# A change to a kernel

A Trainium2 kernel in raw Bass. Each change is traced through the code before it is run; then its result is given, and at the end why.

## The inputs

From the reference program:

~~~python
D_MODEL = 1024
BATCH = 1
SEQ = 256
DEPTH = 2
DEC_BATCH = 8
DEC_SEQ = 4
PAST_LEN = 1024
PAGE_SIZE = 128
HEAD_DIM = 64
N_HEADS = D_MODEL // HEAD_DIM
H_SB = N_HEADS // 2
H_MOBA = N_HEADS - H_SB
MOBA_BLOCK = 256
MOBA_TOPK = 3
NSA_HQ = N_HEADS
NSA_HKV = 4
NSA_GROUP = NSA_HQ // NSA_HKV
CMP_BLOCK = 32
CMP_STRIDE = 16
CMP_HIDDEN = 256
SLC_BLOCK = 64
SLC_TOPK = 16
WINDOW = 512
D_FF = ((8 * D_MODEL + 3 * 256 - 1) // (3 * 256)) * 256
ROPE_THETA = 10000.0
NORM_EPS = 1e-6
SB_QBLOCK = 128
GATHER_QBLOCK = 16
N_EVEN = (DEPTH + 1) // 2
N_ODD = DEPTH // 2
EVEN_IN = 3 * N_HEADS * HEAD_DIM
ODD_IN = NSA_HQ * HEAD_DIM + 6 * NSA_HKV * HEAD_DIM + 3 * NSA_HQ
NEG_BIG = -1e30
FORCE_SCORE = 1e9
kernel_name = 'hybrid_stickbreak_moba_nsa_step'
_drawn_inputs = setup_inputs
def setup_inputs(seed: int = 0) -> dict:
    key = jax.random.key(seed)
    ks = jax.random.split(key, 24)
    n_pages = PAST_LEN // PAGE_SIZE
    n_pool = (5 * DEC_BATCH * n_pages + 3) // 4
    win_eff = min(WINDOW, PAST_LEN)
    f32 = jnp.float32
    def nrm(k, shape, scale=1.0):
        return jax.random.normal(k, shape, f32) * scale
    def gain(k, shape):
        return 1.0 + 0.02 * jax.random.normal(k, shape, f32)
    page_table = jax.random.permutation(ks[0], n_pool)[:DEC_BATCH * n_pages].reshape(DEC_BATCH, n_pages).astype(jnp.int32)
    return {
        'x_prompt': nrm(ks[1], (BATCH, SEQ, D_MODEL)),
        'x_sample': nrm(ks[2], (DEC_BATCH, DEC_SEQ, D_MODEL)),
        'cache_kv0': nrm(ks[3], (N_EVEN, n_pool, PAGE_SIZE, 2, N_HEADS, HEAD_DIM)),
        'cache_kv1': nrm(ks[4], (N_ODD, n_pool, PAGE_SIZE, 4, NSA_HKV, HEAD_DIM)),
        'state_win': nrm(ks[5], (N_ODD, DEC_BATCH, win_eff, 2, NSA_HKV, HEAD_DIM)),
        'page_table': page_table,
        'g_mix0': gain(ks[6], (N_EVEN, D_MODEL)),
        'w_in0': nrm(ks[7], (N_EVEN, D_MODEL, EVEN_IN), D_MODEL ** -0.5),
        'g_q0': gain(ks[8], (N_EVEN, HEAD_DIM)),
        'g_k0': gain(ks[9], (N_EVEN, HEAD_DIM)),
        'w_out0': nrm(ks[10], (N_EVEN, N_HEADS * HEAD_DIM, D_MODEL), (N_HEADS * HEAD_DIM) ** -0.5),
        'g_mix1': gain(ks[11], (N_ODD, D_MODEL)),
        'w_in1': nrm(ks[12], (N_ODD, D_MODEL, ODD_IN), D_MODEL ** -0.5),
        'g_q1': gain(ks[13], (N_ODD, HEAD_DIM)),
        'g_k1': gain(ks[14], (N_ODD, 3, HEAD_DIM)),
        'cmp_pe': nrm(ks[15], (N_ODD, 2, CMP_BLOCK, HEAD_DIM), 0.1),
        'cmp_w1': nrm(ks[16], (N_ODD, 2, CMP_BLOCK * HEAD_DIM, CMP_HIDDEN), (CMP_BLOCK * HEAD_DIM) ** -0.5),
        'cmp_w2': nrm(ks[17], (N_ODD, 2, CMP_HIDDEN, HEAD_DIM), CMP_HIDDEN ** -0.5),
        'w_out1': nrm(ks[18], (N_ODD, NSA_HQ * HEAD_DIM, D_MODEL), (NSA_HQ * HEAD_DIM) ** -0.5),
        'g_ffn': gain(ks[19], (DEPTH, D_MODEL)),
        'w_gu': nrm(ks[20], (DEPTH, D_MODEL, 2 * D_FF), D_MODEL ** -0.5),
        'w_down': nrm(ks[21], (DEPTH, D_FF, D_MODEL), D_FF ** -0.5),
    }
def setup_inputs(seed=0):
    import zlib
    import numpy as np
    out = dict(_drawn_inputs(seed))
    spreads = {}
    factors = {'g_mix0': 2.722,
     'g_q0': 8.0,
     'g_k0': 5.224,
     'g_mix1': 2.819,
     'g_q1': 8.0,
     'g_k1': 4.141,
     'g_ffn': 2.985,
     'cmp_pe': 4.449}
    for name, (base, spread) in spreads.items():
        noise = np.random.default_rng([zlib.crc32(name.encode()), seed]).standard_normal(out[name].shape)
        drawn = base * np.exp(spread * noise) if base else spread * noise
        out[name] = __import__('jax').numpy.asarray(drawn.astype(out[name].dtype))
    for name, factor in factors.items():
        out[name] = (out[name] * factor).astype(out[name].dtype)
    return out
~~~

## The kernel

This version passes the check below. Parts that the changes do not touch are left out, as marked.

~~~python
from contextlib import ExitStack
import concourse.bass as bass
from concourse import mybir
import numpy as np
F32 = mybir.dt.float32
I32 = mybir.dt.int32
ALU = mybir.AluOpType
ACT = mybir.ActivationFunctionType
AX = mybir.AxisListType.X
P = 128
D = 1024
KD = D // P
TP, NB, NQ = 256, 8, 4
TS = NB * NQ
T = TP + TS
PAST, PAGE = 1024, 128
NPG = PAST // PAGE
HD, NH, NKV = 64, 16, 4
DFF = 2816
FT = DFF // P
# ... lines 21 to 23 left out
KVW = NKV * HD
WIN = 512
NWB = WIN // P
NCS = PAST // 16 - 1
NCP = TP // 16 - 1
CH = 256
# ... lines 30 to 50 left out
    half = HD // 2
# ... lines 52 to 75 left out
    at, off = 0, {}
    for name, a in c.items():
        off[name] = (at, a.shape[1])
        at += a.shape[1]
    return np.ascontiguousarray(np.concatenate(list(c.values()), 1).astype(np.float32)), off
def trunk(nc, off, x_prompt, x_sample, cache_kv0, cache_kv1, state_win, page_table, w_in0, w_out0, w_in1, w_out1,
# ... lines 82 to 84 left out
    with ctx:
        def sb(name, cols, dt=F32, rows=P):
            return ctx.enter_context(nc.sbuf_tensor(name, [rows, cols], dt))
        def sem(name):
            return ctx.enter_context(nc.semaphore(name))
        hT = sb("hT", KD * T)[:].rearrange("p (k t) -> p k t", t=T)
        xT = sb("xT", KD * T)[:].rearrange("p (k t) -> p k t", t=T)
        oT = xT
# ... lines 93 to 99 stand in the diff
        big = sb("big", 2 * 8 * 512)
        KT = big[:].rearrange("p (b i n) -> p b i n", b=2, i=8)
# ... lines 102 to 104 left out
        R = sb("rows", 4 * RW)[:].rearrange("p (r n) -> p r n", r=4)
        pq = sb("pq", 2944)
        qb0 = pq[:, 0:2048].rearrange("p (b i c) -> p b i c", b=NB, i=8)
# ... lines 108 to 115 stand in the diff
        vcp = sb("vcp", KVW)
        w2 = sb("w2", 4 * HD)[:].rearrange("p (k h n) -> p k h n", k=2, h=2)
        ct = sb("ct", sum(n for _, n in off.values()))
        gc = sb("gc", 4 * KD)
        gr = sb("gr", 6 * HD)
        pec = sb("pec", 32)
# ... lines 122 to 128 stand in the diff
        gp = sb("gp", NH * 6)[:].rearrange("p (h n) -> p h n", h=NH)
        gs = sb("gs", 12)[:].rearrange("p (g n) -> p g n", g=4)
        st = sb("st", 96)
        osm = sb("osm", 2 * HD)[:].rearrange("p (b n) -> p b n", b=2)
        ps = [ctx.enter_context(nc.psum_tensor(f"ps{i}", [P, 512], F32)) for i in range(8)]
        def C(name, a=0, b=None, rows=P):
            o, n = off[name]
            return ct[0:rows, o + a:o + (n if b is None else b)]
        zero = C("causal", P, P + 1)
        ident = C("ident")
        def rep(ap, axis, n):
            a = ap.unsqueeze(axis)
# ... lines 141 to 147 stand in the diff
        n_ps = [sem(f"meansq{i}") for i in range(4)]
        n_rc = [sem(f"recip{i}") for i in range(4)]
        n_rs = [sem(f"rstd{i}") for i in range(4)]
        n_x = [sem(f"normed{i}") for i in range(4)]
        L2 = range(2)
        in_p, in_e, in_q = ([sem(f"{n}{i}") for i in L2] for n in ("in_done", "in_kept", "in_sample_kept"))
        q_rc, q_rs, q_d = [sem(f"qk_recip{i}") for i in L2], [sem(f"qk_rstd{i}") for i in L2], [sem(f"roped{i}") for i in L2]
        t_p, t_e = [sem(f"qk_turned{i}") for i in L2], [sem(f"qk_kept{i}") for i in L2]
        a_s, a_g, a_m = [sem(f"pscores{i}") for i in L2], sem("psigmoids"), [sem(f"pmax{i}") for i in L2]
        a_e, a_w, a_t = [sem(f"pexp{i}") for i in L2], [sem(f"pweights{i}") for i in L2], [sem(f"pturned{i}") for i in L2]
        a_te, a_pv, a_oe = [sem(f"pkept{i}") for i in L2], [sem(f"pvdone{i}") for i in L2], [sem(f"pokept{i}") for i in L2]
        qb_z, qb_d = [sem(f"qb_zero{i}") for i in L2], [sem(f"qb_ready{i}") for i in L2]
        k_p, k_a, k_d = ([sem(f"{n}{i}") for i in range(3)] for n in ("k_turned", "k_kept_act", "k_kept_dve"))
        k_s, k_n = [sem(f"dscores{i}") for i in L2], [sem(f"dnew{i}") for i in L2]
        r_sg, r_ps = sem("dsigmoids"), [sem(f"scores_read{i}") for i in L2]
        r_m, r_e = [sem(f"dmax{i}") for i in L2], [sem(f"dexp{i}") for i in L2]
        r_w, r_t, r_te = [sem(f"dweights{i}") for i in L2], [sem(f"dturned{i}") for i in L2], [sem(f"dkept{i}") for i in L2]
        v_c, v_x = [sem(f"pv_chunk{i}") for i in L2], [sem(f"heads_picked{i}") for i in L2]
        v_t, v_e = [sem(f"o_turned{i}") for i in L2], [sem(f"o_kept{i}") for i in L2]
        i_m, i_e, i_w, i_p = sem("cmp_max"), sem("cmp_exp"), sem("cmp_probs"), sem("importance")
        i_r = sem("importance_read")
        c_b, c_be, c_h, c_he, c_w, c_we = (sem(n) for n in ("cmp_bias", "cmp_bias_kept", "cmp_hidden", "cmp_silu", "cmp_out", "cmp_kept"))
        p_h, p_he, p_w, p_we = (sem(n) for n in ("pcmp_hidden", "pcmp_silu", "pcmp_out", "pcmp_kept"))
        g_s, g_d, g_l, g_p = sem("gates_done"), sem("gates_stored"), sem("gates_rows"), sem("gates_prompt")
        o_p, o_e = [sem(f"out_done{i}") for i in L2], [sem(f"out_added{i}") for i in L2]
# ... lines 173 to 179 stand in the diff
                 [(0, 0, 8, 2), (1, 512, 8, 2), (2, NQ1, 4, 3), (3, NQ1 + 2 * KVW, 4, 4), (4, NQ1 + 4 * KVW, 4, 5)])
        def full_chunks(l, pos):
# ... lines 182 to 184 left out
        w1_h = cmp_w1[0].rearrange("k (i p) n -> p k i n", p=P)
        plan = []
        def slot_view(s, a, b, **kw):
# ... lines 188 to 209 stand in the diff
            plan.append((("w1", k), p_h, 2 * (k + 1)))
        order = [("k1", 0), ("k1", 1)]
# ... lines 212 to 214 left out
            order += [("v1", 2 * g), ("v1", 2 * g + 1)]
        for kind, b in order:
# ... lines 217 to 223 stand in the diff
            s = i % SLOTS
            fill[s] += 16 * n_dmas(e[0])
            place[e[0]], landed[e[0]] = s, fill[s]
        def take(eng, *name):
            s = place[name]
            eng.wait_ge(s_slot[s], landed[name])
            return ring[:, s, :]
# ... lines 231 to 245 stand in the diff
                                             max_val=cache_kv0.shape[1] - 1), 1)
# ... lines 247 to 257 stand in the diff
                    sp.wait_ge(freed, value)
# ... lines 259 to 295 left out
                for dst, src in jobs:
                    if isinstance(src, tuple):
                        c, b, pg, part = src
                        src = c[page(b, pg), :, part, :].rearrange("g s n -> (g s) n")
                    sp.dma_start(dst, src).then_inc(s_slot[s], 16)
        @block.tensor
        def _(pe):
            mm = nc.tensor.matmul
# ... lines 304 to 310 stand in the diff
                        last = turn(ps[2 * t + j][:, i * P:i * P + WT[t]],
                                    proj[0:WT[t], t, (4 * j + i) * P:(4 * j + i + 1) * P], WT[t])
                    last.then_inc(x_t, 1)
            def mean_rows(i):
                pe.wait_ge(n_sq[i], KD)
# ... lines 316 to 351 left out
            def turn_qk(l, lo, hi):
# ... lines 353 to 357 left out
                for i in range(lo, hi):
# ... lines 359 to 362 left out
                    for j, a in enumerate(cols):
                        last = turn(ps[i % 6][:, j * P:j * P + WT[t]], proj[0:WT[t], t, a:a + P], WT[t])
                    last.then_inc(t_p[l], 1)
# ... lines 366 to 373 stand in the diff
                    mm(ps[h % 2][:, P:3 * P], q[:, P:2 * P], k[:, 0:2 * P], start=True, stop=True).then_inc(a_s[0], 1)
                def turn_w(h):
                    pe.wait_ge(a_w[0], h + 1)
# ... lines 377 to 381 left out
                def values(h):
# ... lines 383 to 387 left out
                    mm(o, proj[:, 0, v:v + HD], pair_first(PTp[:, h % 2, 0:384]), start=True, stop=False)
                    mm(o[:, P:2 * P], proj[:, 1, v:v + HD], PTp[:, h % 2, 256:384], start=False, stop=True).then_inc(a_pv[0], 1)
# ... lines 390 to 399 stand in the diff
                return x[:, 0:256]
            def decode_k0():
                pe.wait_ge(qb_d[0], 1)
                for cc in range(17):
                    if cc < 16:
                        src = take(pe, "k0", cc // 2, cc % 2)
# ... lines 406 to 431 left out
            def turn_o(l, i):
                pe.wait_ge(v_x[l], i + 1)
                if i >= 1:
                    pe.wait_ge(v_e[l], i)
# ... lines 436 to 474 stand in the diff
                    for j in range(4):
# ... lines 476 to 481 left out
            def ffn(l):
# ... lines 483 to 498 left out
                for n in range(8):
                    cg, kh = n // 2, n % 2
                    src = take(pe, "down", l, n)[:, 0:11 * 256].rearrange("p (k n) -> p k n", k=11)
                    if cg >= 2 and kh == 0:
                        pe.wait_ge(d_e[l], 2 * (cg - 1))
                    for j in range(2):
                        for k in range(11):
# ... lines 506 to 564 stand in the diff
                    for hf in range(2):
# ... lines 566 to 570 left out
                hv = hidp.rearrange("p j (h n) -> p j h n", h=NKV)
# ... lines 572 to 580 left out
            def prompt1():
                def scores(h):
                    if h >= 2:
                        pe.wait_ge(a_m[1], h - 1)
                    hb, kv = 64 * (h % 2), h // 4
                    q = qT[hb:hb + 64, h // 2, :]
                    A, B = ps[2 * (h % 2)], ps[2 * (h % 2) + 1]
                    for br, bank in ((0, A), (1, B)):
                        k = kT[hb:hb + 64, 4 * br + kv, :]
                        mm(bank[:, 0:P], q[:, 0:P], k[:, 0:P], start=True, stop=True)
                        mm(bank[:, P:3 * P], q[:, P:2 * P], k[:, 0:2 * P], start=True, stop=True)
                    for t in range(2):
                        last = mm(A[:, 384 + t * NCP:384 + (t + 1) * NCP], q[:, t * P:(t + 1) * P], kcp[hb:hb + 64, kv, :],
                                  start=True, stop=True)
                    last.then_inc(a_s[1], 1)
# ... lines 596 to 606 left out
                def values(h):
# ... lines 608 to 614 left out
                    for br in range(2):
                        v = NQ1 + (3 + 2 * br) * KVW + kv * HD
                        mm(o, proj[:, 0, v:v + HD], X[:, br * 384:br * 384 + 256], start=False, stop=False)
                        last = mm(o[:, P:2 * P], proj[:, 1, v:v + HD], X[:, br * 384 + 256:br * 384 + 384], start=False, stop=br == 1)
                    last.then_inc(a_pv[1], 1)
# ... lines 620 to 629 stand in the diff
                if g >= 1:
                    pe.wait_ge(r_ps[1], g)
                for b2 in range(2):
                    b = 2 * g + b2
                    lo = 64 * b2
# ... lines 635 to 665 left out
            def decode_v1(g):
# ... lines 667 to 684 left out
                for b2 in range(2):
# ... lines 686 to 696 left out
                    mm(o, PT1[0:NCS, 14, lo:lo + 64], vc[0:NCS, b, :], start=False, stop=True).then_inc(v_c[1], 1)
# ... lines 698 to 700 left out
            pe.wait_ge(q_d[0], 6)
# ... lines 702 to 715 stand in the diff
            turn_qk(1, 0, 6)
# ... lines 717 to 742 left out
        def _(act):
            f = nc.scalar.activation
            def copy(out, in_):
                return f(out, in_, ACT.Copy)
# ... lines 747 to 855 left out
            def rows0(g):
                act.wait_ge(k_s[0], 64 * (g + 1))
                act.wait_ge(k_n[0], 4 * (g + 1))
                if g:
                    act.wait_ge(r_t[0], 6 * g)
                for row, s in ((0, SC), (1, -SC)):
                    for j in range(2):
                        f(R[:, row, j * 512:(j + 1) * 512], ps[j][:, :], ACT.Sigmoid, scale=s)
                    last = f(R[:, row, PAST:PAST + TS], ps[4][:, 0:32], ACT.Sigmoid, scale=s)
                last.then_inc(r_sg, 1)
                act.wait_ge(r_m[0], g + 1)
                f(R[:, 3, 0:PAST + TS], R[:, 3, 0:PAST + TS], ACT.Exp, scale=SC, bias=st[:, 40:41],
                  accum_out=st[:, 41:42]).then_inc(r_e[0], 1)
            def keep_o(l, i):
                act.wait_ge(v_t[l], i + 1)
                for b2 in range(2):
                    v = ps[4][0:64, P + 64 * b2:P + 64 * b2 + 64].rearrange("p (i e q) -> p i e q", e=2, q=NQ)
                    c = TP + (2 * i + b2) * NQ
                    for e in range(2):
                        last = copy(oT[e * 64:e * 64 + 64, :, c:c + NQ], v[:, :, e, :])
                last.then_inc(v_e[l], 1)
            def keep_p0(g):
# ... lines 878 to 884 stand in the diff
                        last = copy(PT0[0:TS, y, 8, :], v[0:TS, 0, :])
                    last.then_inc(r_te[0], 1)
            def ffn(l):
                act.wait_ge(n_rc[2 * l + 1], 1)
                f(rst, R[:, 3, T:2 * T], ACT.Sqrt).then_inc(n_rs[2 * l + 1], 1)
                for j in range(FT):
                    a = (j % 2) * T
                    act.wait_ge(u_g[l], j + 1)
# ... lines 893 to 920 stand in the diff
                    W, b = R[:, h % 3, :], 24 * (h % 3)
# ... lines 922 to 962 left out
            def keep_p1(g):
                for i in range(4):
# ... lines 965 to 968 left out
                    else:
# ... lines 970 to 976 stand in the diff
            prompt0()
# ... lines 978 to 993 stand in the diff
                last = f(gates[0:WT[t], t, :], proj[0:WT[t], t, N1 - 48:N1], ACT.Sigmoid)
            last.then_inc(g_s, 1)
            for j in range(4):
                act.wait_ge(p_h, j + 1)
                f(hidp[:, j, :], ps[j][:, 0:NKV * NCP], ACT.Silu, bias=cb[:, j:j + 1]).then_inc(p_he, 1)
# ... lines 999 to 1027 left out
        def _(dve):
            v = nc.vector
            chained = [0]
            def link(ins):
                chained[0] += 1
                ins.then_inc(ch, 1)
                dve.wait_ge(ch, chained[0])
# ... lines 1035 to 1163 left out
            def pick(l, i):
                H = (8, NKV)[l]
                dve.wait_ge(v_c[l], (4 * (i + 1), 2 * (i + 1))[l])
                if i >= 2:
                    dve.wait_ge(v_t[l], i - 1)
                A = R[:, 2, 512:512 + H * HD]
                link(tt(A.rearrange("p (h d) -> p h d", h=H), ps[5][:, 0:H * HD].rearrange("p (h d) -> p h d", h=H),
                        rep(C(f"head{l}"), 2, HD), ALU.mult))
                v.reduce_sum(osm[:, i % 2, :], A.rearrange("p (h d) -> p d h", h=H), AX).then_inc(v_x[l], 1)
# ... lines 1173 to 1176 left out
            def ffn(l):
                norm_cols(2 * l + 1)
                for j in range(FT):
                    a = (j % 2) * T
                    dve.wait_ge(u_p[l], j + 1)
                    if j >= 2:
                        dve.wait_ge(u_a[l], j - 1)
# ... lines 1184 to 1228 stand in the diff
                v.tensor_copy(vcp[0:NCP, :], ps[4][0:NCP, 0:KVW]).then_inc(p_we, 1)
                dve.wait_ge(g_s, 1)
# ... lines 1231 to 1256 left out
                def second(h):
                    W, b, parts = views(h)
                    dve.wait_ge(a_e[1], h + 1)
                    link(v.reciprocal(st[:, b + 18:b + 24], st[:, b + 12:b + 18]))
                    link(tt(st[:, b + 18:b + 24], st[:, b + 18:b + 24], gp[:, h, :], ALU.mult))
                    for x, lo, hi, step in parts:
                        last = tt(x, x, rep(st[:, b + 18 + lo:b + 18 + hi:step], 2, x.shape[2]), ALU.mult)
                    last.then_inc(a_w[1], 1)
# ... lines 1265 to 1291 left out
            def rows1(g):
# ... lines 1293 to 1313 left out
                ts(st[:, 56:58], st[:, 48:50], -SC, None, ALU.mult).then_inc(r_m[1], 1)
                dve.wait_ge(r_e[1], g + 1)
                link(v.reciprocal(st[:, 48:50], st[:, 58:60]))
# ... lines 1317 to 1338 stand in the diff
            dve.wait_ge(g_l, 64)
# ... lines 1340 to 1351 left out
        def _(pool):
# ... lines 1353 to 1387 left out
            for p in range(8):
                for e in range(2):
                    h = 2 * (p % 4) + e
# ... lines 1391 to 1396 stand in the diff
            nc.gpsimd.memset(pq[:, 0:1024], 0.0).then_inc(qb_z[1], 1)
# ... lines 1398 to 1438 left out
def kernel(**inputs):
# ... lines 1440 to 1442 left out
    table, off = constants()
# ... lines 1444 to 1451 left out
    args = [nc.dram_tensor("in_" + n, a.shape, mybir.dt.from_np(a.dtype), kind="ExternalInput").ap() for n, a in arrays.items()]
    args += [nc.dram_tensor(f"out_{i}", s, F32, kind="ExternalOutput").ap() for i, s in enumerate(_OUTS)]
    args.append(nc.dram_tensor("gate_scratch", (NB, NH, NQ, 3), F32, kind="Internal").ap())
# ... lines 1455 to 1457 left out
~~~

## The check

Each version is built for the chip and then run in the instruction-level simulator with its race detector on. The run must end, and the outputs must be finite and agree with the reference within bounds. A version can fail by a data race, a semaphore race, a deadlock, NaN or inf, wrong values, a read of memory that it has not written, or a refusal by the build. The simulator fills memory that was never written with NaN and refuses most reads of bytes that still belong to an earlier tile.

## Change 1, to the kernel above

~~~diff
--- before.py
+++ after.py
@@ -93,7 +93,10 @@
         ring = sb("ring", SLOTS * SLOTW)[:].rearrange("p (s n) -> p s n", s=SLOTS)
         proj_t = sb("proj", 3 * N0)
         proj = proj_t[:].rearrange("p (t n) -> p t n", t=3)
-        w1r = proj_t[:, 0:2 * 16 * CH].rearrange("p (k i n) -> p k i n", k=2, i=16)
+        def w1r(k, i):
+            m = 16 * k + i
+            t, c = (m // 8, m % 8) if m < 24 else ((m - 24) // 4, 8 + m % 4)
+            return proj[:, t, c * CH:(c + 1) * CH]
         qT = sb("qT", KD * T)[:].rearrange("p (k t) -> p k t", t=T)
         kT = sb("kT", KD * T)[:].rearrange("p (k t) -> p k t", t=T)
         x2T, sqT = qT, kT
@@ -108,8 +111,9 @@
         PT0 = pq[:, 0:2304].rearrange("p (y c n) -> p y c n", y=2, c=9)
         qb1 = pq[:, 0:1024].rearrange("p (b i c) -> p b i c", b=NB, i=2)
         PT1 = pq[:, 1024:2944].rearrange("p (j n) -> p j n", j=15)
-        hid = pq[:, 1024:1024 + 4 * 252].rearrange("p (j n) -> p j n", j=4)
-        hidp = pq[:, 1024:1024 + 4 * 60].rearrange("p (j n) -> p j n", j=4)
+        pew = pq[:, 2304:2304 + 2 * CH]
+        hid = pq[:, 2304:2304 + 2 * 252].rearrange("p (j n) -> p j n", j=2)
+        hidp = pq[:, 2304:2304 + 4 * 60].rearrange("p (j n) -> p j n", j=4)
         kc = sb("kc", NB * 2 * NCS)[:].rearrange("p (b i n) -> p b i n", b=NB, i=2)
         vc = sb("vc", NB * KVW)[:].rearrange("p (b n) -> p b n", b=NB)
         kcp = sb("kcp", NKV * NCP)[:].rearrange("p (h n) -> p h n", h=NKV)
@@ -122,7 +126,8 @@
         cb = sb("cb", 4)
         rt = sb("rt", 3)
         rst = R[:, 3, 0:T]
-        smp = sb("smp", 2 * P)[:].rearrange("p (b n) -> p b n", b=2)
+        smp_t = sb("smp", 2 * P)
+        smp = smp_t[:].rearrange("p (b n) -> p b n", b=2)
         pages = sb("pages", NB * NPG, I32, 1)
         ss = sb("ss", 3 * 28)[:].rearrange("p (t n) -> p t n", t=3)
         gates = sb("gates", 3 * 48)[:].rearrange("p (t n) -> p t n", t=3)
@@ -141,7 +146,7 @@
             shape = list(a.shape)
             shape[axis] = n
             return a.broadcast_to(shape)
-        s_page, s_x, s_const, s_kv, s_out, s_w1 = (sem(n) for n in ("s_page", "s_x", "s_const", "s_kv", "s_out", "s_w1"))
+        s_page, s_x, s_first, s_const, s_kv, s_out, s_w1 = (sem(n) for n in ("s_page", "s_x", "s_first", "s_const", "s_kv", "s_out", "s_w1"))
         s_slot = [sem(f"s_slot{i}") for i in range(SLOTS)]
         x_t, x_e, y_t, y_e = sem("x_turned"), sem("x_kept"), sem("y_turned"), sem("y_kept")
         n_sq = [sem(f"squares{i}") for i in range(4)]
@@ -173,7 +178,7 @@
         u_p, u_g, u_u, u_a, u_e = ([sem(f"{n}{i}") for i in L2] for n in ("gu_done", "g_scaled", "u_scaled", "silu_done", "act_kept"))
         c_a = sem("pe_times_w1")
         d_p, d_e = [sem(f"down_done{i}") for i in L2], [sem(f"down_added{i}") for i in L2]
-        ch = sem("vector_chain")
+        ch, pch = sem("vector_chain"), sem("pool_chain")
         nin = [[min(512, n - c) for c in range(0, n, 512)] for n in (N0, N1)]
         IN_ORDER = ([1, 3, 0, 2, 4, 5], [0, 1, 2, 3, 5, 4])
         ROPED = ([(1, 512, 8, 0), (3, 1536, 8, 1)],
@@ -188,22 +193,40 @@
             return ring[:, s, a:b]
         for i, n in enumerate(IN_ORDER[0]):
             plan.append((("in", 0, n), in_p[0], 3 * (i + 1)))
+        plan.insert(1, (("late",), None, 0))
         for cc in range(16):
             plan.append((("k0", cc // 2, cc % 2), k_p[0], 8 * (cc + 1)))
-        for cc in range(16):
-            plan.append((("v0", cc // 2, cc % 2), v_c[0], cc + 1))
+            if cc in (2, 3):
+                plan.append((("w1r", cc - 2), None, 0))
+        steps, nc_steps = [], 0
+        for b in range(NB):
+            if b % 4 == 0:
+                steps.append(("turn", b // 4))
+            for half in range(2):
+                steps.append(("v", b, half))
+                if b >= 1:
+                    for _ in range(4):
+                        steps.append(("c", nc_steps))
+                        nc_steps += 1
+            if b % 2 == 1:
+                steps.append(("pick", b // 2))
+                if b >= 3:
+                    steps.append(("back", b // 2 - 1))
+        steps += [("c", n) for n in range(nc_steps, 8 * (NB + 1))]
+        steps.append(("back", 3))
+        for step in steps:
+            if step[0] == "v":
+                plan.append((("v0", step[1], step[2]), v_c[0], 2 * step[1] + step[2] + 1))
+            elif step[0] == "c" and step[1] % 8 == 0 and step[1] // 8 < NB:
+                plan.append((("cmp", step[1] // 8), k_p[1], step[1] + 8))
         def ffn_plan(l):
             for n in range(2):
                 plan.append((("out", l, n), o_p[l], 4 * (n + 1)))
             for n in range(FT // 2):
                 plan.append((("gu", l, n), u_p[l], 2 * (n + 1)))
-                if l == 0 and n == 4:
-                    plan.append((("w1r",), None, 0))
             for n in range(8):
                 plan.append((("down", l, n), d_p[l], n + 1))
         ffn_plan(0)
-        for b in range(NB):
-            plan.append((("cmp", b), k_p[1], 8 * (b + 1)))
         for i, n in enumerate(IN_ORDER[1]):
             plan.append((("in", 1, n), in_p[1], 3 * (i + 1)))
         for k in range(2):
@@ -217,7 +240,7 @@
             plan.append(((kind, b),) + ((k_p[2], 6 * (b + 1)) if kind == "k1" else (v_c[1], b + 1)))
         ffn_plan(1)
         place, landed, fill = {}, {}, [0] * SLOTS
-        ringed = [e for e in plan if e[0] != ("w1r",)]
+        ringed = [e for e in plan if e[2]]
         def n_dmas(name):
             return {"k0": 4, "v0": 4, "gu": 2, "cmp": NPG, "k1": NPG + 1, "v1": NPG + 1}.get(name[0], 1)
         for i, e in enumerate(ringed):
@@ -231,15 +254,18 @@
         block = ctx.enter_context(nc.Block())
         @block.sync
         def _(sp):
-            sp.dma_start(pages[:], page_table.rearrange("b n -> (b n)").unsqueeze(0)).then_inc(s_page, 16)
-            sp.dma_start(ct[:], consts).then_inc(s_const, 16)
+            n_first = off["group"][0]
+            sp.dma_start(ct[:, 0:n_first], consts[:, 0:n_first]).then_inc(s_first, 16)
             for t in range(2):
                 sp.dma_start(proj[:, t, 0:D], x_prompt[0, t * P:(t + 1) * P, :]).then_inc(s_x, 16)
             sp.dma_start(proj[0:TS, 2, 0:D], x_sample.rearrange("b q d -> (b q) d")).then_inc(s_x, 16)
-            sp.dma_start(gc[:], gcol).then_inc(s_const, 16)
-            sp.dma_start(gr[:], grow).then_inc(s_const, 16)
-            sp.dma_start(pec[:], pecol).then_inc(s_const, 16)
-            sp.dma_start(w2[:, :, :, :], cmp_w2[0].rearrange("k (h p) n -> p k h n", p=P)).then_inc(s_const, 16)
+            sp.dma_start(gc[:], gcol).then_inc(s_first, 16)
+            sp.dma_start(pages[:], page_table.rearrange("b n -> (b n)").unsqueeze(0)).then_inc(s_page, 16)
+            def late_constants():
+                sp.dma_start(ct[:, n_first:], consts[:, n_first:]).then_inc(s_const, 16)
+                sp.dma_start(gr[:], grow).then_inc(s_const, 16)
+                sp.dma_start(pec[:], pecol).then_inc(s_const, 16)
+                sp.dma_start(w2[:, :, :, :], cmp_w2[0].rearrange("k (h p) n -> p k h n", p=P)).then_inc(s_const, 16)
             sp.wait_ge(s_page, 16)
             def page(b, pg):
                 return bass.ds(sp.value_load(pages[0:1, b * NPG + pg:b * NPG + pg + 1], min_val=0,
@@ -247,11 +273,21 @@
             i = 0
             for name, _, _ in plan:
                 kind = name[0]
+                if kind == "late":
+                    late_constants()
+                    continue
                 if kind == "w1r":
-                    sp.wait_ge(o_p[0], 1)
-                    sp.wait_ge(s_kv, 48)
-                    sp.dma_start(w1r[:, 0], w1_h[:, 0]).then_inc(s_w1, 16)
-                    sp.dma_start(w1r[:, 1], w1_h[:, 1]).then_inc(s_w1, 16)
+                    if name[1] == 0:
+                        sp.wait_ge(t_p[0], 12)
+                        sp.wait_ge(s_kv, 48)
+                        for t in range(3):
+                            sp.dma_start(proj[:, t, 0:8 * CH].rearrange("p (i n) -> p i n", n=CH),
+                                         w1_h[:, t // 2, 8 * (t % 2):8 * (t % 2) + 8, :]).then_inc(s_w1, 16)
+                    else:
+                        sp.wait_ge(a_pv[0], NH)
+                        for t in range(2):
+                            sp.dma_start(proj[:, t, 8 * CH:12 * CH].rearrange("p (i n) -> p i n", n=CH),
+                                         w1_h[:, 1, 8 + 4 * t:12 + 4 * t, :]).then_inc(s_w1, 16)
                     continue
                 if i >= SLOTS:
                     _, freed, value = ringed[i - SLOTS]
@@ -304,7 +340,7 @@
             def turn(out, in_, rows=P):
                 return nc.tensor.transpose(out, in_, C("ident", 0, rows, rows))
             pe.wait_ge(s_x, 48)
-            pe.wait_ge(s_const, 80)
+            pe.wait_ge(s_first, 32)
             for t in range(3):
                 for j in range(2):
                     for i in range(4):
@@ -366,8 +402,10 @@
                 pe.wait_ge(t_e[l], hi)
             def prompt0():
                 def scores(h):
-                    if h >= 2:
-                        pe.wait_ge(a_w[0], h - 1)
+                    if h >= 10:
+                        pe.wait_ge(a_m[0], h - 9)
+                    elif h >= 2:
+                        pe.wait_ge(a_g, h - 1)
                     hb = 64 * (h % 2)
                     q, k = qT[hb:hb + 64, h // 2, :], kT[hb:hb + 64, h // 2, :]
                     mm(ps[h % 2][:, 0:P], q[:, 0:P], k[:, 0:P], start=True, stop=True)
@@ -390,10 +428,10 @@
                 scores(0)
                 scores(1)
                 for h in range(NH + 1):
+                    if h + 2 < NH:
+                        scores(h + 2)
                     if h < NH:
                         turn_w(h)
-                    if h + 2 < NH:
-                        scores(h + 2)
                     if h >= 1:
                         values(h - 1)
             def pair_first(x):
@@ -436,39 +474,35 @@
                 if l == 1:
                     pe.wait_ge(i_r, min(i + 3, 4))
                 turn(ps[4][0:64, P:2 * P], osm[:, i % 2, :]).then_inc(v_t[l], 1)
-            def decode_v0(g):
+            def turn_weights0(g):
                 pe.wait_ge(r_w[0], 2 * (g + 1))
                 for i in range(6):
                     y, c0 = i // 3, 4 * (i % 3)
                     n = g * 6 + i
-                    if n >= 2:
-                        pe.wait_ge(r_te[0], n - 1)
+                    if n >= 1:
+                        pe.wait_ge(r_te[0], n)
                     for c in range(c0, min(c0 + 4, 9)):
                         w = P if c < 8 else TS
-                        last = turn(ps[6 + i % 2][0:w, (c - c0) * P:(c - c0 + 1) * P], R[:, 3 * y, c * P:c * P + w])
+                        last = turn(ps[7][0:w, (c - c0) * P:(c - c0 + 1) * P], R[:, 3 * y, c * P:c * P + w])
                     last.then_inc(r_t[0], 1)
                 pe.wait_ge(r_te[0], 6 * (g + 1))
-                for bl in range(4):
-                    b = 4 * g + bl
-                    n = b // 2
-                    if bl % 2 == 0 and n >= 1:
-                        pe.wait_ge(v_x[0], n)
-                    for half in range(2):
-                        src = take(pe, "v0", b, half)
-                        for r in range(4):
-                            c = half * 4 + r
-                            for y in range(2):
-                                lo = (bl % 2) * 64 + y * 32
-                                last = mm(ps[5][lo:lo + 32, :], PT0[:, y, c, 32 * bl:32 * bl + 32],
-                                          src[:, r * D + y * 512:r * D + (y + 1) * 512], start=c == 0, stop=False)
-                        if half == 1:
-                            for y in range(2):
-                                lo = (bl % 2) * 64 + y * 32
-                                last = mm(ps[5][lo:lo + 32, :], PT0[0:TS, y, 8, 32 * bl:32 * bl + 32],
-                                          proj[0:TS, 2, 2 * D + y * 512:2 * D + (y + 1) * 512], start=False, stop=True)
-                        last.then_inc(v_c[0], 1)
-                    if bl % 2 == 1 and n >= 1:
-                        turn_o(0, n - 1)
+            def values0(b, half):
+                bl = b % 4
+                if b % 2 == 0 and half == 0 and b >= 2:
+                    pe.wait_ge(v_x[0], b // 2)
+                src = take(pe, "v0", b, half)
+                for r in range(4):
+                    c = half * 4 + r
+                    for y in range(2):
+                        lo = (bl % 2) * 64 + y * 32
+                        last = mm(ps[5][lo:lo + 32, :], PT0[:, y, c, 32 * bl:32 * bl + 32],
+                                  src[:, r * D + y * 512:r * D + (y + 1) * 512], start=c == 0, stop=False)
+                if half == 1:
+                    for y in range(2):
+                        lo = (bl % 2) * 64 + y * 32
+                        last = mm(ps[5][lo:lo + 32, :], PT0[0:TS, y, 8, 32 * bl:32 * bl + 32],
+                                  proj[0:TS, 2, 2 * D + y * 512:2 * D + (y + 1) * 512], start=False, stop=True)
+                last.then_inc(v_c[0], 1)
             def project_out(l):
                 for n in range(2):
                     src = take(pe, "out", l, n).rearrange("p (k n) -> p k n", k=8)
@@ -506,59 +540,66 @@
                             last = mm(ps[(cg % 2) * 2 + j][:, 0:T], src[:, k, j * P:(j + 1) * P], actT[:, kh * 11 + k, :],
                                       start=kh == 0 and k == 0, stop=kh == 1 and k == 10)
                     last.then_inc(d_p[l], 1)
-            def compress_cache():
-                pe.wait_ge(s_w1, 32)
-                pe.wait_ge(d_e[0], KD)
-                pe.wait_ge(c_a, 1)
-                for j in range(4):
-                    last = mm(ps[4][:, j:j + 1], R[:, 0, j * P:(j + 1) * P], C("mean", 0, 1), start=True, stop=True)
-                last.then_inc(c_b, 1)
-                def second(b):
-                    pe.wait_ge(c_he, 4 * (b + 1))
-                    if b >= 1:
-                        pe.wait_ge(c_we, b)
-                    else:
-                        pe.wait_ge(c_be, 1)
-                    hv = hid.rearrange("p j (h n) -> p j h n", h=NKV)
-                    for par in range(2):
-                        for kp in range(2):
-                            for hf in range(2):
-                                mm(ps[5][par * 64:par * 64 + 64, kp * NCS:(kp + 1) * NCS], w2[:, 0, hf, :], hv[:, hf, 2 * kp + par, :],
-                                   start=hf == 0, stop=hf == 1)
-                    for h in range(NKV):
+            def second_k(b):
+                pe.wait_ge(c_he, 4 * b + 2)
+                if b >= 1:
+                    pe.wait_ge(c_we, 2 * b)
+                for par in range(2):
+                    for kp in range(2):
                         for hf in range(2):
-                            last = mm(ps[4][0:NCS, h * HD:(h + 1) * HD], hv[:, 2 + hf, h, :], w2[:, 1, hf, :],
-                                      start=hf == 0, stop=hf == 1)
-                    last.then_inc(c_w, 1)
-                for bb in range(NB + 1):
-                    if bb < NB:
-                        src = take(pe, "cmp", bb)
-                    if bb >= 1:
+                            h = 2 * kp + par
+                            last = mm(ps[6][par * 64:par * 64 + 64, kp * NCS:(kp + 1) * NCS], w2[:, 0, hf, :],
+                                      hid[:, hf, h * NCS:(h + 1) * NCS], start=hf == 0, stop=hf == 1)
+                last.then_inc(c_w, 1)
+            def second_v(b):
+                pe.wait_ge(c_he, 4 * b + 4)
+                pe.wait_ge(c_we, 2 * b + 1)
+                for h in range(NKV):
+                    for hf in range(2):
+                        last = mm(ps[6][0:NCS, P + h * HD:P + (h + 1) * HD], hid[:, hf, h * NCS:(h + 1) * NCS], w2[:, 1, hf, :],
+                                  start=hf == 0, stop=hf == 1)
+                last.then_inc(c_w, 1)
+            cmp_src = [None]
+            def compress(n):
+                bb, i = n // 8, n % 8
+                if n == 0:
+                    pe.wait_ge(r_ps[0], 2)
+                    pe.wait_ge(r_sg, 2)
+                    pe.wait_ge(c_a, 1)
+                    for j in range(4):
+                        last = mm(ps[0][:, j:j + 1], pew[:, j * P:(j + 1) * P], C("mean", 0, 1), start=True, stop=True)
+                    last.then_inc(c_b, 1)
+                    pe.wait_ge(c_be, 1)
+                if bb < NB:
+                    if i == 0:
+                        cmp_src[0] = take(pe, "cmp", bb)
+                    if n >= 2:
+                        pe.wait_ge((k_a, k_d)[n % 2][1], n // 2)
+                    for r in range(4):
+                        a = (4 * (i % 2) + r) * 512 + (i // 2) * P
+                        last = turn(ps[2 + n % 2][:, r * P:(r + 1) * P], cmp_src[0][:, a:a + P])
+                    last.then_inc(k_p[1], 1)
+                if bb >= 1:
+                    b, j = bb - 1, i // 2
+                    if i == 0:
                         pe.wait_ge(k_a[1], 4 * bb)
                         pe.wait_ge(k_d[1], 4 * bb)
-                    for i in range(8):
-                        if bb < NB:
-                            n = bb * 8 + i
-                            if n >= 2:
-                                pe.wait_ge((k_a, k_d)[n % 2][1], n // 2)
-                            for r in range(4):
-                                a = (4 * (i % 2) + r) * 512 + (i // 2) * P
-                                last = turn(ps[6 + n % 2][:, r * P:(r + 1) * P], src[:, a:a + P])
-                            last.then_inc(k_p[1], 1)
-                        if bb >= 1:
-                            b, j = bb - 1, i // 2
-                            if b >= 1 and i == 1:
-                                second(b - 1)
-                            if i % 2 == 0 and b >= 1:
-                                pe.wait_ge(c_he, 4 * (b - 1) + j + 1)
-                            for o in range(8 * (i % 2), 8 * (i % 2) + 8):
-                                last = mm(ps[j][:, 0:NKV * NCS], w1r[:, j // 2, o, (j % 2) * P:(j % 2 + 1) * P],
-                                          KT[:, b % 2, (j // 2) * 4:(j // 2) * 4 + 4, o:o + 8 * (NCS - 1) + 1:8],
-                                          start=o == 0, stop=o == 15)
-                            if i % 2 == 1:
-                                last.then_inc(c_h, 1)
-                second(NB - 1)
-                pe.wait_ge(c_we, NB)
+                        if b == 0:
+                            pe.wait_ge(s_w1, 80)
+                    if i % 2 == 0 and 4 * b + j >= 2:
+                        pe.wait_ge(c_he, 4 * b + j - 1)
+                    for o in range(8 * (i % 2), 8 * (i % 2) + 8):
+                        last = mm(ps[j % 2][:, 0:NKV * NCS], w1r(j // 2, o)[:, (j % 2) * P:(j % 2 + 1) * P],
+                                  KT[:, b % 2, (j // 2) * 4:(j // 2) * 4 + 4, o:o + 8 * (NCS - 1) + 1:8],
+                                  start=o == 0, stop=o == 15)
+                    if i % 2 == 1:
+                        last.then_inc(c_h, 1)
+                    if i == 4:
+                        second_k(b)
+                    if i == 0 and b >= 1:
+                        second_v(b - 1)
+                    if n == 8 * (NB + 1) - 1:
+                        second_v(b)
             def compress_prompt():
                 for k in range(2):
                     src = take(pe, "w1", k).rearrange("p (i n) -> p i n", i=16)
@@ -620,10 +661,10 @@
                 scores(0)
                 scores(1)
                 for h in range(NH + 1):
+                    if h + 2 < NH:
+                        scores(h + 2)
                     if h < NH:
                         turn_w(h)
-                    if h + 2 < NH:
-                        scores(h + 2)
                     if h >= 1:
                         values(h - 1)
             def decode_k1(g):
@@ -702,14 +743,21 @@
             turn_qk(0, 0, 12)
             prompt0()
             decode_k0()
-            for g in range(2):
-                decode_v0(g)
-            turn_o(0, 3)
+            for step in steps:
+                if step[0] == "turn":
+                    turn_weights0(step[1])
+                elif step[0] == "v":
+                    values0(*step[1:])
+                elif step[0] == "back":
+                    turn_o(0, step[1])
+                elif step[0] == "c":
+                    compress(step[1])
             pe.wait_ge(a_oe[0], 8)
             pe.wait_ge(v_e[0], 4)
+            pe.wait_ge(c_we, 2 * NB)
             project_out(0)
             ffn(0)
-            compress_cache()
+            pe.wait_ge(d_e[0], 5)
             project_in(1)
             pe.wait_ge(in_e[1], 3 * len(nin[1]))
             pe.wait_ge(q_d[1], 6)
@@ -878,7 +926,7 @@
                 for i in range(6):
                     y, c0 = i // 3, 4 * (i % 3)
                     act.wait_ge(r_t[0], g * 6 + i + 1)
-                    v = ps[6 + i % 2][:, :].rearrange("p (c n) -> p c n", c=4)
+                    v = ps[7][:, :].rearrange("p (c n) -> p c n", c=4)
                     if i % 3 < 2:
                         last = copy(PT0[:, y, c0:c0 + 4, :], v)
                     else:
@@ -893,28 +941,23 @@
                     if j >= 2:
                         act.wait_ge(u_e[l], j - 1)
                     f(R[:, 1, a:a + T], R[:, 0, a:a + T], ACT.Silu).then_inc(u_a[l], 1)
-            def compress_cache():
-                act.wait_ge(c_be, 1)
-                for bb in range(NB + 1):
-                    for i in range(8):
-                        if bb < NB and i % 2 == 0:
-                            act.wait_ge(k_p[1], bb * 8 + i + 1)
-                            if bb >= 2:
-                                act.wait_ge(c_h, 4 * (bb - 1))
-                            keep_pairs(f, copy, bb, i, ps[6]).then_inc(k_a[1], 1)
-                        if bb >= 1 and i % 2 == 1:
-                            b, j = bb - 1, i // 2
-                            act.wait_ge(c_h, 4 * b + j + 1)
-                            if b >= 1:
-                                act.wait_ge(c_w, b)
-                            f(hid[:, j, :], ps[j][:, 0:NKV * NCS], ACT.Silu, bias=cb[:, j:j + 1]).then_inc(c_he, 1)
-            def keep_pairs(f_, cp, bb, i, bank):
-                blk = i // 2
-                for e in range(2):
-                    for par in range(2):
-                        last = cp(KT[par * 64:par * 64 + 64, bb % 2, 2 * blk + e, (i % 2) * 256:(i % 2) * 256 + 256],
-                                  bank[e * 64:e * 64 + 64, par::2])
-                return last
+            def compress(n):
+                bb, i = n // 8, n % 8
+                if bb < NB and i % 2 == 0:
+                    act.wait_ge(k_p[1], n + 1)
+                    if bb >= 2:
+                        act.wait_ge(c_h, 4 * (bb - 1))
+                    for e in range(2):
+                        for par in range(2):
+                            last = copy(KT[par * 64:par * 64 + 64, bb % 2, i + e, 0:256], ps[2][e * 64:e * 64 + 64, par::2])
+                    last.then_inc(k_a[1], 1)
+                if bb >= 1 and i % 2 == 1:
+                    b, j = bb - 1, i // 2
+                    act.wait_ge(c_be, 1)
+                    act.wait_ge(c_h, 4 * b + j + 1)
+                    if j >= 2 or b >= 1:
+                        act.wait_ge(c_w, 2 * b + j // 2)
+                    f(hid[:, j % 2, :], ps[j % 2][:, 0:NKV * NCS], ACT.Silu, bias=cb[:, j:j + 1]).then_inc(c_he, 1)
             def prompt1():
                 def probs(h):
                     act.wait_ge(a_m[1], h + 1)
@@ -970,7 +1013,6 @@
                         copy(PT1[0:TS, 12:14, :], v[0:TS, 0:2, :])
                         last = copy(PT1[0:NCS, 14, :], v[0:NCS, 2, :])
                     last.then_inc(r_te[1], 1)
-            act.wait_ge(s_const, 80)
             squares(0, x_e)
             project_in(0)
             keep_qk(0, 0, 12)
@@ -978,16 +1020,18 @@
             keep_k0(0)
             rows0(0)
             keep_k0(1)
-            keep_p0(0)
-            rows0(1)
-            keep_o(0, 0)
-            keep_p0(1)
-            for i in range(1, 4):
-                keep_o(0, i)
+            for step in steps:
+                if step[0] == "turn":
+                    keep_p0(step[1])
+                    if step[1] == 0:
+                        rows0(1)
+                elif step[0] == "back":
+                    keep_o(0, step[1])
+                elif step[0] == "c":
+                    compress(step[1])
             squares(1, o_e[0])
             ffn(0)
             squares(2, d_e[0])
-            compress_cache()
             project_in(1)
             keep_qk(1, 0, 8)
             for t in range(3):
@@ -1184,45 +1228,32 @@
                         dve.wait_ge(u_e[l], j - 1)
                     tt(R[:, 0, a:a + T], ps[2 * (j % 3)][:, 0:T], rst, ALU.mult).then_inc(u_g[l], 1)
                     tt(R[:, 2, a:a + T], ps[2 * (j % 3) + 1][:, 0:T], rst, ALU.mult).then_inc(u_u[l], 1)
-                if l == 0:
-                    dve.wait_ge(u_a[l], FT)
-                    dve.wait_ge(s_w1, 32)
-                    for i in range(16):
-                        for k in range(2):
-                            acc, w, s_ = R[:, 0, k * CH:(k + 1) * CH], w1r[:, k, i, :], pec[:, k * 16 + i:k * 16 + i + 1]
-                            if i == 0:
-                                last = ts(acc, w, s_, None, ALU.mult)
-                            else:
-                                last = v.scalar_tensor_tensor(acc, w, s_, acc, ALU.mult, ALU.add)
-                        if i < 15:
-                            link(last)
-                    last.then_inc(c_a, 1)
                 for i in range(KD):
                     cg, j = i // 2, i % 2
                     dve.wait_ge(d_p[l], 2 * (cg + 1))
                     tt(hT[:, i, :], hT[:, i, :], ps[(cg % 2) * 2 + j][:, 0:T], ALU.add).then_inc(d_e[l], 1)
-            def compress_cache():
-                dve.wait_ge(c_b, 1)
-                ts(cb[:, :], ps[4][:, 0:4], float(D), None, ALU.mult).then_inc(c_be, 1)
-                def keep_second(b):
-                    dve.wait_ge(c_w, b + 1)
-                    v.tensor_copy(kc[:, b, :, :], ps[5][:, 0:2 * NCS].rearrange("p (i n) -> p i n", i=2))
-                    v.tensor_copy(vc[0:NCS, b, :], ps[4][0:NCS, 0:KVW]).then_inc(c_we, 1)
-                for bb in range(NB + 1):
-                    for i in range(1, 8, 2):
-                        if bb < NB:
-                            dve.wait_ge(k_p[1], bb * 8 + i + 1)
-                            if bb >= 2:
-                                dve.wait_ge(c_h, 4 * (bb - 1))
-                            blk = i // 2
-                            for e in range(2):
-                                for par in range(2):
-                                    last = v.tensor_copy(KT[par * 64:par * 64 + 64, bb % 2, 2 * blk + e, 256:512],
-                                                         ps[7][e * 64:e * 64 + 64, par::2])
-                            last.then_inc(k_d[1], 1)
-                        if bb >= 2 and i == 1:
-                            keep_second(bb - 2)
-                keep_second(NB - 1)
+            def compress(n):
+                bb, i = n // 8, n % 8
+                if n == 0:
+                    dve.wait_ge(c_b, 1)
+                    ts(cb[:, :], ps[0][:, 0:4], float(D), None, ALU.mult).then_inc(c_be, 1)
+                if bb < NB and i % 2 == 1:
+                    dve.wait_ge(k_p[1], n + 1)
+                    if bb >= 2:
+                        dve.wait_ge(c_h, 4 * (bb - 1))
+                    for e in range(2):
+                        for par in range(2):
+                            last = v.tensor_copy(KT[par * 64:par * 64 + 64, bb % 2, i - 1 + e, 256:512],
+                                                 ps[3][e * 64:e * 64 + 64, par::2])
+                    last.then_inc(k_d[1], 1)
+                if i == 5 and bb >= 1:
+                    dve.wait_ge(c_w, 2 * (bb - 1) + 1)
+                    v.tensor_copy(kc[:, bb - 1, :, :], ps[6][:, 0:2 * NCS].rearrange("p (i n) -> p i n", i=2)).then_inc(c_we, 1)
+                last_step = n == 8 * (NB + 1) - 1
+                if (i == 1 and bb >= 2) or last_step:
+                    b = bb - 1 if last_step else bb - 2
+                    dve.wait_ge(c_w, 2 * b + 2)
+                    v.tensor_copy(vc[0:NCS, b, :], ps[6][0:NCS, P:P + KVW]).then_inc(c_we, 1)
             def prompt1():
                 dve.wait_ge(p_w, 1)
                 v.tensor_copy(kcp[:, :, :], ps[5][:, 0:NKV * NCP].rearrange("p (h n) -> p h n", h=NKV))
@@ -1317,22 +1348,25 @@
                 link(tt(st[:, 48:50], st[:, 48:50], gs[:, g, 1:3], ALU.mult))
                 ts(S[:, 0:PAST + TS], S[:, 0:PAST + TS], st[:, 48:49], None, ALU.mult)
                 ts(W[:, 0:WIN + TS], W[:, 0:WIN + TS], st[:, 49:50], None, ALU.mult).then_inc(r_w[1], 1)
-            dve.wait_ge(s_const, 80)
+            dve.wait_ge(s_first, 32)
             dve.wait_ge(x_e, 6)
             for k in range(KD):
                 ts(xT[:, k, :], hT[:, k, :], gc[:, k:k + 1], None, ALU.mult).then_inc(n_x[0], 1)
             norm_rows(0)
+            dve.wait_ge(s_const, 64)
             norm_rope(0)
             prompt0()
             keep_k0(0)
             rows0(0)
             keep_k0(1)
             rows0(1)
-            for i in range(4):
-                pick(0, i)
+            for step in steps:
+                if step[0] == "pick":
+                    pick(0, step[1])
+                elif step[0] == "c":
+                    compress(step[1])
             project_out(0)
             ffn(0)
-            compress_cache()
             norm_rows(2)
             norm_rope(1)
             prompt1()
@@ -1391,6 +1425,21 @@
                     last = nc.gpsimd.tensor_copy(qb0[e * 64:e * 64 + 64, :, p, h * NQ:(h + 1) * NQ],
                                                  qT[e * 64:e * 64 + 64, p, TP:T].rearrange("p (b q) -> p b q", q=NQ))
             last.then_inc(qb_d[0], 1)
+            pool.wait_ge(s_const, 64)
+            pool.wait_ge(s_w1, 80)
+            n_ch = 0
+            for i in range(16):
+                for k in range(2):
+                    acc, e = pew[:, k * CH:(k + 1) * CH], pec[:, k * 16 + i:k * 16 + i + 1]
+                    if i == 0:
+                        nc.gpsimd.tensor_scalar(acc, w1r(k, i), e, None, ALU.mult).then_inc(pch, 1)
+                        n_ch += 1
+                        continue
+                    pool.wait_ge(pch, n_ch)
+                    nc.gpsimd.tensor_scalar(smp_t[:, 0:CH], w1r(k, i), e, None, ALU.mult).then_inc(pch, 1)
+                    pool.wait_ge(pch, n_ch + 1)
+                    nc.gpsimd.tensor_tensor(acc, acc, smp_t[:, 0:CH], ALU.add).then_inc(c_a if (i, k) == (15, 1) else pch, 1)
+                    n_ch += 2
             scale_by_gain(1, x2T, o_e[0])
             gate_up(0)
             scale_by_gain(2, xT, d_e[0])
~~~

### Trace

1. The diff, hunk by hunk.
 - `w1r` becomes a function over `proj` columns.
 - `pew` and `hid`/`hidp` sit at `pq` 2304 and up; `smp_t` names the flat `smp`.
 - New semaphores are `s_first` and `pch`.
 - The plan gains `late`, two `w1r` entries and a shared `steps` list mixing v0, turn, pick, back and cmp work.
 - SP splits the constants and loads w1 in five DMAs.
 - PE scores wait on `a_g`/`a_m`, and scores(h+2) moves before turn_w(h) in both prompts.
 - Weight turns use only ps[7]. Compression uses ps[0..1] (hidden), ps[2..3] (turns) and ps[6] (second layer).
 - ACT and DVE follow `steps`. ACT drops its `s_const` wait.
 - Pool computes the pe-times-w1 sum.
 - `d_e[0]` >= 5 precedes project_in(1).

2. w1 layout. m=0..7 gives t=0, m=8..15 t=1, m=16..23 t=2, each c=0..7. m=24..27 gives t=0, c=8..11, and m=28..31 gives t=1, c=8..11. The DMAs load (t//2, 8*(t%2)), so k=0 rows 0..7, k=0 rows 8..15, k=1 rows 0..7, then k=1 rows 8..11 and 12..15. These match. The highest column is 12*256 = 3072. proj[:, 2, 2048:3072], which `values0` reads for sample V, is untouched.

3. Are those proj bytes free when w1 lands? The first part waits `t_p[0]` >= 12, after all q/k turns, and `s_kv` >= 48 for the stores. The second overwrites prompt V and waits `a_pv[0]` >= NH, after the last `values`. SP's stall there needs no later ring fill, since prompt0 takes nothing from the ring. Five DMAs give 80, the value waited. Closed by `sp.wait_ge(a_pv[0], NH)`.

4. Constants. ct's first part plus gc give `s_first` 32. The four late DMAs give 64, which DVE waits before `norm_rope(0)` and Pool before reading pec. PE reads w2 in second_k after `c_a`, which follows Pool's wait. ACT's `squares(0, x_e)` starts from `x_e`, behind PE's `s_first` wait. Whether every early constant precedes "group" lies in left-out lines, as does any other `s_const` wait.

5. Pool chain. At i=0 the two products raise pch to 1 and 2, n_ch=2. At i=1,k=0: wait 2, product to smp_t (3), wait 3, add (4), n_ch=4. The final add raises `c_a` instead. The Trainium skill's GPSIMD page says consecutive Pool instructions are no barrier between cores; here every dependent pair has a wait anyway. All operands are SBUF. smp_t is written after `s_w1` 80, hence after prompt0's PE work, which follows project_in(0).

6. pq overlap. PT0 ends at 2304. pew is 2304:2816 and hid 2304:2808, so they overlap. PE reads pew at c0 (`c_b`), DVE raises `c_be`, and ACT waits `c_be` before any hid write. PE's reads of pew are therefore complete. hidp (2304:2544) follows the last `c_we` and lies inside PT1 as the old hidp did; qb1 stops at 1024.

7. Ring. Order is v(0,0), v(0,1), v(1,0), cmp0, v(1,1), v(2,0), cmp1, and so on, the same list PE walks. cmp0 frees at `k_p[1]` 8, reached at c7, and only v(1,1) must be resident alongside it. A cycle would need a single slot; `place` is built from `e[2]` nonzero entries, so late and w1r are skipped in both counts. At the end c56 takes cmp7, c64..71 take nothing.

8. First compress trip. c0 follows v(1,0). PE waits `r_ps[0]` 2, `r_sg` 2 and `c_a`. Could r_sg 2 never come? ACT does keep_p0(0), then rows0(1), needing `r_t[0]` 6 from turn_weights0(0), already issued. DVE finishes rows0(1), then reaches c0 before pick 0. So ps[0..3] and ps[4] are read out before reuse.

9. Turn banks and KT. n=2 waits `k_a` 1 before rewriting ps[2]; n=3 waits `k_d` 1 for ps[3]. For bb=2, the copies wait `c_h` 4, freeing KT buffer 0. At bb=1,i=0 PE waits k_a 4 and k_d 4. `i+e` and `i-1+e` equal the old `2*blk+e`.

10. Hidden banks and hid, b=0: j=0 in ps[0], j=1 in ps[1], j=2 waits `c_he` 1, j=3 waits 2. second_k(0) at i=4 waits c_he 2; ACT's j=2 write waits c_w 1. second_v(0) comes at bb=2,i=0 with c_he 4 and c_we 1. ACT's b=1,j=0 waits c_w 2. Middle, b=3: second_k waits c_he 14, c_we 6; second_v waits 16 and 7. Last: n=71 raises c_h 32, ACT gives c_he 32, second_v(7) waits c_we 15, and DVE's `last_step` copy waits c_w 16 and gives c_we 16. No cycle.

11. ps[6] holds K columns 0:126 and V columns 128:384. The Trainium skill's PSUM page forbids two engines in one bank and quadrant at once. second_v waits for the K copy, second_k for the previous V copy, so alternation is strict. Each start/stop pair closes before the next begins, so cleared bits harm no open group.

12. Values, picks and backs. v(2,0) waits v_x 1 from pick 0 (v_c 4). pick 2 waits v_t 1, from back 0 at b=3; pick 3 waits v_t 2, from back 1 at b=5. turn_o(1) waits v_e 1. Turn 1 writes ps[7] after r_te 6; ACT overwrites PT0 only after r_t 7, behind the b=3 values on PE. pick writes R row 2 while the turns read rows 0 and 3.

13. Prompt reorder. scores(2) waits a_g 1 (head 0's bank), scores(9) waits 8, scores(10) waits a_m 1 (head 8). No wait depends on a turn issued later. Does score completion still guard the R buffers? In prompt1 `R[:, h % 3, :]` gives three buffers: scores(h+2) still follows turn_w(h-1), whose buffer is reused. For prompt0 the buffer choice, the increments of a_g and a_m, and any a_t wait are left out; this stays the main risk.

14. Leaving layer 0. project_out waits c_we 16, v_e 4, a_oe 8; k_a and k_d 32 were waited at bb=8. Before project_in(1), `d_e[0]` 5 means the add reading bank 0 (i=4) is done, while i=5..7 read banks 1..3. If the first group accumulates eight xT chunks in bank 0, the input from `scale_by_gain(2, xT, d_e[0])` needs d_e 8 before it ends. That bank order is left out, though the constant 5 fits it exactly.

15. Weighing. No printed line yields a fault. The riskiest new access is hid/pew sharing with Pool's sum, closed by `act.wait_ge(c_be, 1)`. Remaining doubt is a race in prompt0's buffers or the first project_in(1) bank. The forecast is a pass.

Verdict before the run: it passes the check (chance of passing: 77 in 100).

### Result

The version passed the check.

## Why change 1 passed

A near version failed with a data race:

~~~text
PsumBankConflict: PSUM bank conflict (core 0): PE WRITE(ps6) and the earlier DVE READ(ps6) both use PSUM bank 6, partitions 0-31, and nothing orders them: the earlier instruction is DVE instruction #439 and engine PE is only synchronized with DVE instructions through #438.
Prior Instruction I-13066 : DVE TensorCopy wait:S[cmp_out]>=16 out=[dt.float32@vc_set+1792:[[2048, 63], [1, 256]]] in=[dt.float32@ps6_set+128:[[512, 63], [1, 256]]]  update:S[cmp_kept]++1
[cut]
~~~

From that version to this one:

~~~diff
--- before.py
+++ after.py
@@ -755,6 +755,8 @@
             pe.wait_ge(a_oe[0], 8)
             pe.wait_ge(v_e[0], 4)
+            pe.wait_ge(c_we, 2 * NB)
             project_out(0)
             ffn(0)
+            pe.wait_ge(d_e[0], 5)
             project_in(1)
             pe.wait_ge(in_e[1], 3 * len(nin[1]))
~~~

The easiest place to break is the hand-off of bank 6 from compression to later PE work. `second_v(7)` writes `ps[6][0:NCS, P + h * HD:...]` and raises `c_w` to 16. DVE's `last_step` copy waits for 16, reads that bank into `vc` and raises `c_we` to 16. Inside compression PE waits only up to `pe.wait_ge(c_we, 2 * b + 1)`, which is 15 at b=7. That covers the last K copy, not the V copy.

The passing version closes the gap with `pe.wait_ge(c_we, 2 * NB)` before `project_out(0)`. The near version lacks it. Its message names exactly that copy: a DVE TensorCopy with `cmp_out` >= 16, reading ps6 from column 128 on 63 partitions, DVE #439, while PE is synchronized only through #438 (likely the last K copy). Which later PE write hit ps6 is not named.

The rule is in the message and on the PSUM page: two engines on one bank and quadrant must be ordered. The old `compress_cache` ended with `pe.wait_ge(c_we, NB)`, which did this job for banks 4 and 5; removing the block required a replacement.

The near version also lacks `pe.wait_ge(d_e[0], 5)`. It orders the i=4 add's read of bank 0 before `project_in(1)`. No run shows it missing alone.

On a chip. No chip run of this version is shown, and a pass in the simulator leaves that open.

The trace in hindsight. The forecast was right. Steps 10 and 14 hold the deciding facts: PE has waited `c_we` only to 15 in `second_v(7)`, DVE then gives 16, and PE waits 16 before `project_out(0)`. The trace never says that this last wait protects the V copy's read of ps[6], and step 15 calls the `hid`/`pew` sharing the riskiest access instead. Steps 4, 13 and 14 rested partly on left-out lines: the early constants, the `a_g`/`a_m` increments and buffers, and the bank order in `project_in(1)`. The pass settles those doubts for the simulator only.

To carry over. When a block that ends in a drain wait is spread through other work and moved to new PSUM banks, compare the last count the writing engine has waited with the last evacuation's count, and check that a wait covers the difference before the bank's next user.
